# A change to a kernel

A Trainium2 kernel in raw Bass. Each change is traced through the code before it is run; then its result is given, and at the end why.

## The inputs

From the reference program:

~~~python
D_MODEL = 1024
BATCH = 1
SEQ = 256
DEPTH = 2
MEM_LEN = 256
HEAD_DIM = 64
N_SELF_HEADS = 12
N_KV_HEADS_SWA = 3
N_CROSS_HEADS = 4
SWA_WINDOW = 128
BLOCK = 128
ROPE_THETA = 10000.0
D_FF = 3584
N_EXPERTS = 8
TOP_K = 2
RMS_EPS = 1e-6
N_MIXERS = 2
MAX_START = 4096
SELF_W = N_SELF_HEADS * HEAD_DIM
KV_W_SWA = N_KV_HEADS_SWA * HEAD_DIM
CROSS_W = N_CROSS_HEADS * HEAD_DIM
IN_W_SWA = SELF_W + 2 * KV_W_SWA + CROSS_W
IN_W_SB = 3 * SELF_W + CROSS_W
MIX_W = SELF_W + CROSS_W
kernel_name = "hybrid_swa_stickbreak_memx_moe"
_drawn_inputs = setup_inputs
def setup_inputs(seed: int = 0) -> dict:
    key = jax.random.key(seed)
    ks = jax.random.split(key, 32)
    f32 = jnp.float32
    def nrm(k, shape, fan_in):
        return jax.random.normal(k, shape, f32) * (fan_in ** -0.5)
    def gain(k):
        return 1.0 + 0.05 * jax.random.normal(k, (D_MODEL,), f32)
    x = jax.random.normal(ks[0], (BATCH, SEQ, D_MODEL), f32)
    mem = jax.random.normal(ks[1], (BATCH, MEM_LEN, D_MODEL), f32)
    start = jax.random.randint(ks[2], (BATCH, 1), 0, MAX_START, dtype=jnp.int32)
    positions = start + jnp.arange(SEQ, dtype=jnp.int32)[None, :]
    return {
        "x": x,
        "mem": mem,
        "positions": positions,
        "l0_attn_pre_g": gain(ks[3]),
        "l0_mem_g": gain(ks[4]),
        "l0_w_in": nrm(ks[5], (D_MODEL, IN_W_SWA), D_MODEL),
        "l0_w_mem_kv": nrm(ks[6], (D_MODEL, 2 * CROSS_W), D_MODEL),
        "l0_sinks": 0.5 * jax.random.normal(ks[7], (N_SELF_HEADS,), f32),
        "l0_w_out": nrm(ks[8], (MIX_W, D_MODEL), MIX_W),
        "l0_attn_post_g": gain(ks[9]),
        "l0_ffn_pre_g": gain(ks[10]),
        "l0_w_gate": nrm(ks[11], (D_MODEL, D_FF), D_MODEL),
        "l0_w_up": nrm(ks[12], (D_MODEL, D_FF), D_MODEL),
        "l0_w_down": nrm(ks[13], (D_FF, D_MODEL), D_FF),
        "l0_ffn_post_g": gain(ks[14]),
        "l1_attn_pre_g": gain(ks[15]),
        "l1_mem_g": gain(ks[16]),
        "l1_w_in": nrm(ks[17], (D_MODEL, IN_W_SB), D_MODEL),
        "l1_w_mem_kv": nrm(ks[18], (D_MODEL, 2 * CROSS_W), D_MODEL),
        "l1_w_out": nrm(ks[19], (MIX_W, D_MODEL), MIX_W),
        "l1_attn_post_g": gain(ks[20]),
        "l1_ffn_pre_g": gain(ks[21]),
        "l1_w_router": nrm(ks[22], (D_MODEL, N_EXPERTS), D_MODEL),
        "l1_w_gate": nrm(ks[23], (N_EXPERTS, D_MODEL, D_FF), D_MODEL),
        "l1_w_up": nrm(ks[24], (N_EXPERTS, D_MODEL, D_FF), D_MODEL),
        "l1_w_down": nrm(ks[25], (N_EXPERTS, D_FF, D_MODEL), D_FF),
        "l1_ffn_post_g": gain(ks[26]),
    }
def setup_inputs(seed=0):
    import zlib
    import numpy as np
    out = dict(_drawn_inputs(seed))
    spreads = {}
    factors = {'l1_mem_g': 8.0}
    for name, (base, spread) in spreads.items():
        noise = np.random.default_rng([zlib.crc32(name.encode()), seed]).standard_normal(out[name].shape)
        drawn = base * np.exp(spread * noise) if base else spread * noise
        out[name] = __import__('jax').numpy.asarray(drawn.astype(out[name].dtype))
    for name, factor in factors.items():
        out[name] = (out[name] * factor).astype(out[name].dtype)
    return out
~~~

## The kernel

This version passes the check below. Parts that the changes do not touch are left out, as marked.

~~~python
from contextlib import ExitStack
import concourse.bass as bass
from concourse import mybir
P = 128
D = 1024
KD = D // P
S = 256
NT = S // P
HD = 64
NH = 12
NKV = 3
NC = 4
# ... lines 13 to 18 left out
NE = 8
CAP = 96
MAX_OVER = 2 * S // (CAP + 1)
MAX_JOBS = NE + MAX_OVER
# ... lines 23 to 94 left out
def trunk(nc, t):
    with ExitStack() as ctx:
# ... lines 97 to 131 left out
        before = work[:, P:2 * P]
# ... lines 133 to 150 left out
        wr = sb("wr", [P, KD, NE])
# ... lines 152 to 154 left out
        mask2 = sb("mask2", [P, NT, 2, NE])
        chosen = sb("chosen", [P, NT, NE])
        chosen_b = sb("chosen_b", [P, NT, NE], BF16)
        ones_b = sb("ones_b", [P, P], BF16)
        before_b = sb("before_b", [P, P], BF16)
        rank = sb("rank", [P, NT, NE])
        over = sb("over", [P, 4, NE])
        over_sel = sb("over_sel", [P, MAX_OVER, NE])
        junk8 = sb("junk8", [P, 16])
        slot_of = sb("slot_of", [P, NT, NE])
        second = rank
        third = top_v
        moved_by = sb("moved_by", [P, NE])
        expert_at = sb("expert_at", [P, NE])
# ... lines 169 to 370 left out
        def _(pe):
# ... lines 372 to 878 left out
            for tt in range(NT):
# ... lines 880 to 882 left out
                for k in range(KD):
                    ins = pe.matmul(bank(0, tt * NE, (tt + 1) * NE), xT[:, k, tt * P:(tt + 1) * P],
# ... lines 885 to 891 left out
            pe.matmul(bank(5, 0, NE), before_b[:, :], chosen_b[:, 0, :], start=True, stop=True)
            pe.matmul(bank(5, NE, 2 * NE), ones_b[:, :], chosen_b[:, 0, :], start=True, stop=False)
            pe.matmul(bank(5, NE, 2 * NE), before_b[:, :], chosen_b[:, 1, :], start=False, stop=True)
            pe.matmul(bank(5, 2 * NE, 3 * NE), ones_b[:, :], chosen_b[:, 0, :], start=True, stop=False)
            ins = pe.matmul(bank(5, 2 * NE, 3 * NE), ones_b[:, :], chosen_b[:, 1, :], start=False, stop=True)
# ... lines 897 to 909 left out
            last_job = pe.value_load(job_i[0:1, MAX_OVER + 1:MAX_OVER + 2], min_val=NE - 1, max_val=MAX_JOBS - 1)
            for b in range(8):
                pe.wait_ge(drained[b], bk.count[b])
            def expert_job(j, last):
# ... lines 914 to 917 left out
                def expert_cols(kind, blk):
                    w = FB_E[blk] // QUAD
                    b0 = 0 if kind == "g" else NGRP
                    for k in range(KD):
                        x = landed(kind, blk, k)
                        for g in range(NGRP):
                            for c in range(QUAD):
                                ins = pe.matmul(psum[G * c:G * c + G, b0 + g, 0:w], picked[:, k, G * g:G * g + G],
                                                x[:, w * c:w * c + w], start=(k == 0), stop=(k == KD - 1),
                                                skip_group_check=True)
                        ins.then_inc(eaten, 1)
                def expert_down(blk):
                    pe.wait_ge(turned_ok, 2 * j + blk + 1)
                    h = turned_e[blk].rearrange("p (g c s) -> p g c s", g=NGRP, s=G)
                    n = FB_E[blk] // P // 2
                    for i in range(n):
                        x = landed("d", blk, i).rearrange("p (c n) -> p c n", c=2)
                        first, final = blk == 0 and i == 0, blk == 1 and i == n - 1
                        for c in range(2):
                            for q, (hf, g) in enumerate(((0, 0), (0, 1), (0, 2), (1, 0))):
                                pe.matmul(psum[G * q:G * q + G, 6, :], h[:, g, 2 * i + c, :],
                                          x[:, c, hf * 512:(hf + 1) * 512], start=(first and c == 0),
                                          stop=(final and c == 1), skip_group_check=True)
                        for q, (g, c) in enumerate(((1, 0), (2, 0), (1, 1), (2, 1))):
                            ins = pe.matmul(psum[G * q:G * q + G, 7, :], h[:, g, 2 * i + c, :], x[:, c, 512:1024],
                                            start=first, stop=final, skip_group_check=True)
                        ins.then_inc(eaten, 1)
                def next_rows():
                    pe.wait_ge(rows_in, 16 * j + 16)
                    pe.wait_ge(gate_out, 2 * j + 2)
                    for k in range(KD):
                        ins = pe.transpose(bank(k // 4, k % 4 * CAP, (k % 4 + 1) * CAP),
                                           x_rows[0:CAP, k * P:(k + 1) * P], ident[0:CAP, 0:CAP])
                    ins.then_inc(x_full, 1)
                def turn_last():
                    pe.wait_ge(pick_last_ok, 1)
                    pe.wait_ge(gate_out, 2 * j + 2)
                    for tt in range(NT):
                        ins = pe.transpose(bank(0, tt * P, (tt + 1) * P), pick_last[:, tt, :], ident[:, :])
                    ins.then_inc(x_full, 1)
                pe.wait_ge(picked_ok, j + 1)
                expert_cols("g", 0)
                expert_cols("u", 0)
                pe.wait_ge(gate_out, 2 * j + 1)
                expert_cols("g", 1)
                pe.wait_ge(up_out, 2 * j + 1)
                expert_cols("u", 1)
                pe.wait_ge(y_out, j + 1)
                pe.wait_ge(y_mid, j + 1)
                expert_down(0)
                if last:
                    turn_last()
                else:
                    next_rows()
                expert_down(1)
                if not last:
                    return
                pe.wait_ge(pickT_ok, 1)
                def others(tt, first):
                    pe.wait_ge(whole_lo, tt + 1)
                    for hf in range(2):
                        b = 2 + 2 * tt + hf
                        for n, x in enumerate(whole):
                            ins = pe.matmul(bank(b), ident_r, x[:, tt, hf * 512:(hf + 1) * 512],
                                            start=(first and n == 0), stop=(not first and n == 1),
                                            skip_group_check=True)
                        if not first:
                            ins.then_inc(back_full, 1)
                def own(tt, first):
                    for hf in range(2):
                        b, cs = 2 + 2 * tt + hf, slice(hf * 512, (hf + 1) * 512)
                        pe.wait_ge(y_hi_ok, hf + 1)
                        pe.matmul(bank(b), pickT[0:CAP, tt, :], y_parts[0][0:CAP, cs],
                                  start=first, stop=False, skip_group_check=True)
                        pe.wait_ge(y_lo_ok, hf + 1)
                        ins = pe.matmul(bank(b), pickT[0:CAP, tt, :], y_parts[1][0:CAP, cs],
                                        start=False, stop=not first, skip_group_check=True)
                        if not first:
                            ins.then_inc(back_full, 1)
                others(0, True)
# ... lines 998 to 1004 stand in the diff
        def _(act):
            links = [0]
            def link(ins):
                links[0] += 1
                ins.then_inc(act_chain, 1)
                act.wait_ge(act_chain, links[0])
            def copy(label, out, src, scale=None):
                act.wait_ge(*bk.full(label))
                act.activation(out, src, ACT.Copy, scale=1.0 if scale is None else scale)\
                    .then_inc(bk.empty_sem(label), 1)
            def square_sum(norm, tt, out, src):
                act.activation(out, src, ACT.Square, accum_out=ssq[:, norm, tt:tt + 1]).then_inc(summed, 1)
            def drain_turned(tag, dst, tiles=range(NT)):
                for tt in tiles:
                    label = (tag, tt, 0)
                    copy(label, dst[:, 0:4, tt * P:(tt + 1) * P],
                         bank(bk.at[label][0]).rearrange("p (c s) -> p c s", c=4))
            def exps(u, i, layer, nk):
                K = nk * P
                if u >= 2 and u != UNITS1[0][0] and u != UNITS1[1][0]:
                    for b in range(2):
                        act.wait_ge(*bk.full(("pT", u - 2, b)))
                act.wait_ge(max_ok, u + 1)
                if layer == 0 and i < NKV:
                    act.activation(esink[:, u, :], esink[:, u, :], ACT.Exp)
                for b in range(2):
                    for s2 in range(2):
                        h = 2 * s2 + b
                        ins = act.activation(probs[:, u % 2, b, s2, 0:K], bank(2 * (u % 2) + b, s2 * K, (s2 + 1) * K),
                                             ACT.Exp, scale=SCALE, bias=nmax[:, u, h:h + 1],
                                             accum_out=psum_e[:, u, h:h + 1])
                    ins.then_inc(bk.empty_sem(("s", u, b)), 1)
            def turned_probs(u, nk):
                copy(("pT", u, 0), probsT(u)[:, 0, :, 0:nk, :],
                     bank(4).rearrange("p (h k q) -> p h k q", h=2, k=2)[:, :, 0:nk, :])
            def mixed(u, i, tt):
                copy(("o", u), mixT[:, 2 * i:2 * i + 2, tt * P:(tt + 1) * P],
                     bank(bk.at["o", u][0], 0, 256).rearrange("p (c s) -> p c s", c=2))
            def attend(units):
                for s in range(len(units) + 2):
                    if s >= 2:
                        u, keys = units[s - 2][0], units[s - 2][6]
                        nk = (keys[1] - keys[0]) // P
                        turned_probs(u, nk)
                    if s == 3:
                        copy(("qcT", 0), qcT, bank(7).rearrange("p (c s) -> p c s", c=2))
                    if s < len(units):
                        u, layer, i, keys = (units[s][x] for x in (0, 1, 2, 6))
                        exps(u, i, layer, (keys[1] - keys[0]) // P)
                    if s == 0:
                        for tt in range(NT):
                            queries_in("b", tt)
                    if s == len(units) + 1:
                        cut_high0(0)
                        cut_high0(1)
                    if s >= 2:
                        mixed(*(units[s - 2][x] for x in (0, 2, 3)))
            def raise_part(label, out, src):
                act.wait_ge(*bk.full(label))
                act.activation(out, src, ACT.Copy).then_inc(part_hi, 1)
            def cut_high(m, n, round_no, free):
                act.wait_ge(raw_full[n % RAW], round_no)
                if free is not None:
                    act.wait_ge(*free)
                act.activation(w_hi[:, m % CUT, :], raw[:, n % RAW, :], ACT.Copy).then_inc(hi_ok, 1)
            def cut_high0(m):
                n = FFN0 + m
                cut_high(m, n, 16 * (n // RAW + 1), cut_free[m - CUT] if m >= CUT else cut0_free[(7, 4, 5)[m]])
            def cut_high_in(i):
                n = 2 + i
                act.wait_ge(raw_full[n % RAW], 16 * (n // RAW + 1))
                if i >= CUT:
                    act.wait_ge(*cut0_free[(0, 1, 2, 3, 3)[i - CUT]])
                act.activation(cut0_parts(i)[0], cut0_raw(i), ACT.Copy).then_inc(hi_ok, 1)
            def raise_turned(tag, tt):
                for hf in range(2):
                    label = (tag, tt, hf)
                    raise_part(label, x_hi[:, 4 * hf:4 * hf + 4, tt * P:(tt + 1) * P],
                               bank(bk.at[label][0]).rearrange("p (c s) -> p c s", c=4))
            for norm in (MEM0, PRE0):
# ... lines 1085 to 1222 left out
            cut_high1st(8)
            queries(0)
            cut_high1st(9)
            stick_out(4)
            stick_out(5)
            log_terms(0, 1)
            cut_high1st(10)
            queries(1)
            cut_high1st(11)
            stick_exp(0)
            stick_exp(1)
            stick_out(0)
            stick_out(1)
            cut_high1st(12)
            log_terms(2, 3)
            cut_high1st(13)
            cut_high1st(14)
            stick_exp(2)
            stick_exp(3)
            stick_out(2)
            stick_out(3)
            def drain_rows(tt):
                for hf in range(2):
                    label = ("f1T", tt, hf)
                    copy(label, xT[:, 4 * hf:4 * hf + 4, tt * P:(tt + 1) * P],
                         bank(bk.at[label][0]).rearrange("p (c s) -> p c s", c=4))
            post_norm(POST1, 0, ("mix", 1), spare)
            pre_norm(FPRE1, 0, 4)
            post_norm(POST1, 1, ("mix", 1), spare)
            drain_rows(0)
            pre_norm(FPRE1, 1, 4)
            drain_rows(1)
            for tt in range(NT):
                act.wait_ge(rstd_ok, NORM_COUNT[FPRE1, tt])
                act.activation(rows[:, tt, :], xn[:, tt, :], ACT.Copy, scale=rstd[:, FPRE1, tt:tt + 1])\
                    .then_inc(rows_ok, 1)
            act.wait_ge(gap_ok, 1)
            act.activation(gate2[:, :, 1:2], gate2[:, :, 0:1], ACT.Exp).then_inc(gexp_ok, 1)
            copy(("pre-gather", 0), picked[:, 0:4, :], bank(4, 0, 4 * CAP).rearrange("p (k s) -> p k s", k=4))
            act.sem_inc(picked_ok, 1)
            act.sem_inc(y_out, 1)
            act.wait_ge(tables_ok, 1)
            last_job = act.value_load(job_i[0:1, MAX_OVER + 1:MAX_OVER + 2], min_val=NE - 1, max_val=MAX_JOBS - 1)
            def others_high(tt):
                act.wait_ge(whole_in[tt], 16)
                act.activation(whole[0][:, tt, :], part0[:, tt, :], ACT.Copy).then_inc(whole_hi, 1)
            def expert_job(j, last):
                def gate(blk):
                    w = FB_E[blk] // QUAD
                    act.wait_ge(eaten, NJP * j + piece_at["g", blk, KD - 1] + 1)
                    if blk == 1:
                        act.wait_ge(up_out, 2 * j + 1)
                    act.activation(act_e[:, 0:NGRP * w].rearrange("p (g c) -> p g c", g=NGRP),
                                   psum[:, 0:NGRP, 0:w], ACT.Silu).then_inc(gate_out, 1)
                gate(0)
                gate(1)
                act.wait_ge(x_full, j + 1)
                if last:
                    act.activation(ident_r, ident[:, :], ACT.Copy)
                    act.activation(pickT, bank(0, 0, 2 * P).rearrange("p (t s) -> p t s", t=NT), ACT.Copy)\
                        .then_inc(pickT_ok, 1)
                    act.wait_ge(eaten, NJP * j + piece_at["d", 1, 0])
                    others_high(0)
                    others_high(1)
                else:
                    act.activation(picked.rearrange("p (b k) s -> p b k s", b=2),
                                   psum[:, 0:2, 0:4 * CAP].rearrange("p b (k s) -> p b k s", k=4), ACT.Copy)\
                        .then_inc(picked_ok, 1)
                act.wait_ge(table_ok, 1)
                act.wait_ge(moved, 16 * j + TABLED)
                act.wait_ge(eaten, NJP * j + NJP)
                act.activation(y_low[G:2 * G, :], psum[2 * G:3 * G, 7, :], ACT.Copy)
                act.activation(y_low[2 * G:3 * G, :], psum[3 * G:4 * G, 7, :], ACT.Copy)
                act.activation(y_sb[0:G, 512:1024], psum[3 * G:4 * G, 6, :], ACT.Copy).then_inc(y_low_ok, 1)
                act.activation(y_sb[0:CAP, 0:512], psum[0:CAP, 6, :], ACT.Copy,
                               scale=gate_of[0:CAP, bass.ds(j, 1)]).then_inc(y_out, 1)
                if last:
                    act.wait_ge(y_out, j + 2)
                    for hf in range(2):
                        if hf == 1:
# ... lines 1303 to 1309 stand in the diff
                act.wait_ge(back_full, 2 * tt + 2)
                square_sum(FPOST1, tt, spare[:, tt, :],
                           psum[:, 2 + 2 * tt:4 + 2 * tt, :].rearrange("p a b -> p (a b)"))
        @block.vector
        def _(dve):
            links = [0]
            def link(ins):
                links[0] += 1
                ins.then_inc(dve_chain, 1)
                dve.wait_ge(dve_chain, links[0])
            def copy(label, out, src, scale=None):
                dve.wait_ge(*bk.full(label))
                ins = dve.tensor_copy(out, src) if scale is None else \
                    dve.tensor_scalar(out, src, scale, None, ALU.mult)
                ins.then_inc(bk.empty_sem(label), 1)
            def inverse_rms(norm, tt):
                dve.wait_ge(rstd_ok, NORM_COUNT[norm, tt])
            def gain_here(norm, tt):
                if tt == 0:
                    dve.wait_ge(gain_in[norm % NG], 16 * (norm // NG))
            def scale_rows(norm, tt, out, src):
                gain_here(norm, tt)
                inverse_rms(norm, tt)
                ins = dve.scalar_tensor_tensor(out=out, in0=src, scalar=rstd[:, norm, tt:tt + 1],
                                               in1=gains[:, norm % NG, :], op0=ALU.mult, op1=ALU.mult)
                ins.then_inc(scaled, 1)
                dve.wait_ge(scaled, NORM_COUNT[norm, tt])
            def drain_turned(tag, dst, tiles=range(NT)):
                for tt in tiles:
                    label = (tag, tt, 1)
                    copy(label, dst[:, 4:8, tt * P:(tt + 1) * P],
                         bank(bk.at[label][0]).rearrange("p (c s) -> p c s", c=4))
            def add_normed(norm, tt, out, src):
                dve.tensor_tensor(out[:, tt, :], src, gains[:, norm % NG, :], ALU.mult).then_inc(scaled, 1)
                dve.wait_ge(scaled, NORM_COUNT[norm, tt])
                inverse_rms(norm, tt)
                dve.scalar_tensor_tensor(out=hres[:, tt, :], in0=out[:, tt, :], scalar=rstd[:, norm, tt:tt + 1],
                                         in1=hres[:, tt, :], op0=ALU.mult, op1=ALU.add).then_inc(added, 1)
            def post_norm(norm, tt, labels, out):
                at = bk.at[labels + (tt, 0)][0]
                gain_here(norm, tt)
                dve.wait_ge(summed, NORM_COUNT[norm, tt])
                add_normed(norm, tt, out, psum[:, at:at + 2, :].rearrange("p a b -> p (a b)"))
                for hf in range(2):
                    dve.sem_inc(bk.empty_sem(labels + (tt, hf)), 1)
            def pre_norm(norm, tt, src):
                scale_rows(norm, tt, xn[:, tt, :], src[:, tt, :])
            def row_max(u, layer, i, tt, nk):
                K = nk * P
                for b in range(2):
                    dve.wait_ge(*bk.full(("s", u, b)))
                src = psum[:, 2 * (u % 2):2 * (u % 2) + 2, 0:2 * K].rearrange("p b (h k) -> p b h k", h=2)
                link(dve.tensor_reduce(nmax[:, u, :].rearrange("p (h b) -> p b h", b=2), src, AX.X, ALU.max))
                if layer == 0 and i < NKV:
                    link(dve.scalar_tensor_tensor(out=nmax[:, u, :], in0=nmax[:, u, :], scalar=-SCALE,
                                                  in1=nsinks[:, 4 * i:4 * i + 4], op0=ALU.mult, op1=ALU.min))
                    dve.tensor_tensor(esink[:, u, :], nmax[:, u, :], sinks[:, 4 * i:4 * i + 4], ALU.add)\
                        .then_inc(max_ok, 1)
                else:
                    dve.tensor_scalar(nmax[:, u, :], nmax[:, u, :], -SCALE, None, ALU.mult).then_inc(max_ok, 1)
            def normalise(u, layer, i, nk):
                for b in range(2):
                    dve.wait_ge(*bk.empty(("s", u, b)))
                if layer == 0 and i < NKV:
                    link(dve.tensor_tensor(psum_e[:, u, :], psum_e[:, u, :], esink[:, u, :], ALU.add))
                link(dve.reciprocal(recip[:, u, :], psum_e[:, u, :]))
                for b in range(2):
                    for s2 in range(2):
                        x = probs[:, u % 2, b, s2, 0:nk * P]
                        h = 2 * s2 + b
                        ins = dve.tensor_scalar(x, x, recip[:, u, h:h + 1], None, ALU.mult)
                ins.then_inc(norm_ok, 1)
            def turned_probs(u, nk):
                copy(("pT", u, 1), probsT(u)[:, 1, :, 0:nk, :],
                     bank(5).rearrange("p (h k q) -> p h k q", h=2, k=2)[:, :, 0:nk, :])
            def attend(units):
                for s in range(len(units) + 2):
                    if s < len(units):
                        u, layer, i, tt, keys = (units[s][x] for x in (0, 1, 2, 3, 6))
                        row_max(u, layer, i, tt, (keys[1] - keys[0]) // P)
# ... lines 1390 to 1619 left out
            logits = [bank(0, tt * NE, (tt + 1) * NE) for tt in range(NT)]
# ... lines 1621 to 1627 left out
            link(dve.tensor_tensor(mask2[:, :, :, :],
                                   iota_s[:, 0:NE].unsqueeze(1).unsqueeze(1).to_broadcast((P, NT, 2, NE)),
                                   top_i[:, :, 0:2].unsqueeze(3).to_broadcast((P, NT, 2, NE)), ALU.is_equal))
            dve.tensor_tensor(chosen_b[:, :, :], mask2[:, :, 0, :], mask2[:, :, 1, :], ALU.add)\
                .then_inc(chosen_ok, 1)
            link(dve.tensor_tensor(chosen[:, :, :], mask2[:, :, 0, :], mask2[:, :, 1, :], ALU.add))
            dve.tensor_tensor(gate2[:, :, 0:1], top_v[:, :, 1:2], top_v[:, :, 0:1], ALU.subtract).then_inc(gap_raw, 1)
            inverse_rms(FPRE1, NT - 1)
            dve.wait_ge(gap_raw, 1)
            dve.tensor_tensor(gate2[:, :, 0:1], gate2[:, :, 0:1], rstd[:, FPRE1, :].unsqueeze(2), ALU.mult)\
                .then_inc(gap_ok, 1)
            dve.wait_ge(*bk.full(("rank",)))
            dve.tensor_copy(over[:, 0, :], bank(5, 2 * NE, 3 * NE))
            dve.scalar_tensor_tensor(out=rank[:, :, :], in0=bank(5, 0, NT * NE).rearrange("p (t e) -> p t e", t=NT),
                                     scalar=1.0, in1=chosen[:, :, :], op0=ALU.add, op1=ALU.mult)\
                .then_inc(bk.empty_sem(("rank",)), 1)
            dve.wait_ge(*bk.empty(("rank",)))
            for tt in range(NT):
                ins = dve.tensor_scalar(pick[:, tt, :], iota_s[:, :], rank[:, tt, 0:1], -1.0, ALU.subtract,
                                        ALU.is_equal)
            ins.then_inc(pick_ok, 1)
            link(dve.tensor_scalar(slot_of[:, :, :], rank[:, :, :], -1.0, None, ALU.add))
            link(dve.tensor_scalar(over[:, 1, :], over[:, 0, :], float(CAP), None, ALU.is_gt))
            link(dve.scalar_tensor_tensor(out=over[:, 3, :], in0=over[:, 0, :], scalar=float(2 * CAP),
                                          in1=over[:, 1, :], op0=ALU.is_gt, op1=ALU.add))
            link(dve.tensor_tensor_scan(over[:, 2, :], ones[:, 0:NE], over[:, 3, :], 0.0, ALU.mult, ALU.add))
            for c in range(2):
                dve.tensor_scalar(job_f[:, MAX_OVER + c:MAX_OVER + c + 1], over[:, 2, NE - 1:NE], float(NE - c), None,
                                  ALU.add)
            link(dve.tensor_tensor(over_sel[:, :, :], over[:, 2, :].unsqueeze(1).to_broadcast((P, MAX_OVER, NE)),
                                   iota_s[:, 0:MAX_OVER].unsqueeze(2).to_broadcast((P, MAX_OVER, NE)), ALU.is_le))
            link(dve.tensor_reduce(job_f[:, 0:MAX_OVER], over_sel[:, :, :], AX.X, ALU.add))
            dve.tensor_copy(job_i[:, :], job_f[:, :]).then_inc(tables_ok, 1)
            copy(("pre-gather", 1), picked[:, 4:8, :], bank(5, 0, 4 * CAP).rearrange("p (k s) -> p k s", k=4))
            dve.sem_inc(y_mid, 1)
            dve.wait_ge(gexp_ok, 1)
            link(dve.tensor_scalar(gate2[:, :, 2:3], gate2[:, :, 1:2], 1.0, None, ALU.add))
            link(dve.reciprocal(gate2[:, :, 2:3], gate2[:, :, 2:3]))
            link(dve.tensor_tensor(gate2[:, :, 3:4], gate2[:, :, 1:2], gate2[:, :, 2:3], ALU.mult))
            dve.tensor_copy(entry[:, :, :, 2:3].bitcast(F32), gate2[:, :, 2:4].unsqueeze(3))
            dve.wait_ge(slots_ok, 1)
            for tt in range(NT):
                for c in range(2):
                    ins = dve.scalar_tensor_tensor(out=junk8[:, 0:NE], in0=slot_of[:, tt, :], scalar=1.0,
                                                   in1=mask2[:, tt, c, :], op0=ALU.mult, op1=ALU.mult,
                                                   accum_out=row_f[:, tt, c:c + 1])
                    link(ins)
            dve.tensor_copy(row_i[:, :, :], row_f[:, :, :]).then_inc(entries_ok, 1)
            dve.wait_ge(tables_ok, 1)
            last_job = dve.value_load(job_i[0:1, MAX_OVER + 1:MAX_OVER + 2], min_val=NE - 1, max_val=MAX_JOBS - 1)
            def others_low(tt):
                dve.wait_ge(whole_hi, tt + 1)
                dve.tensor_tensor(whole[1][:, tt, :], part0[:, tt, :],
                                  whole[0][:, tt, :].bitcast(F32), ALU.subtract).then_inc(whole_lo, 1)
            def expert_job(j, last):
                def hidden(blk):
                    w = FB_E[blk] // QUAD
                    x = hid_e[:, 0:NGRP * w]
                    if blk == 1:
                        dve.wait_ge(turned_ok, 2 * j + 1)
                    dve.wait_ge(gate_out, 2 * j + blk + 1)
                    dve.wait_ge(eaten, NJP * j + piece_at["u", blk, KD - 1] + 1)
                    dve.tensor_tensor(x.rearrange("p (g c r) -> p g c r", g=NGRP, r=G),
                                      act_e[:, 0:NGRP * w].rearrange("p (g r c) -> p g c r", g=NGRP, r=G),
                                      psum[:, NGRP:2 * NGRP, 0:w].rearrange("p g (r c) -> p g c r", r=G),
                                      ALU.mult).then_inc(up_out, 1)
                    dve.wait_ge(up_out, 2 * j + blk + 1)
                    dve.transpose(turned_e[blk], x).then_inc(turned_ok, 1)
                hidden(0)
                hidden(1)
                if last:
                    for tt in range(NT):
                        others_low(tt)
                dve.wait_ge(table_ok, 1)
                dve.wait_ge(y_low_ok, j + 1)
                for g in (1, 2):
                    ins = dve.tensor_tensor(y_sb[G * g:G * g + G, 512:1024], psum[G * (g - 1):G * g, 7, :],
                                            y_low[G * g:G * g + G, :], ALU.add)
                ins.then_inc(y_mid, 1)
                dve.wait_ge(y_mid, j + 2)
                dve.tensor_scalar(y_sb[0:CAP, 512:1024], y_sb[0:CAP, 512:1024], gate_of[0:CAP, bass.ds(j, 1)], None,
                                  ALU.mult).then_inc(y_rows, 1)
                if last:
                    for hf in range(2):
                        cs = slice(hf * 512, (hf + 1) * 512)
# ... lines 1713 to 1719 stand in the diff
            for tt in range(NT):
                dve.wait_ge(summed, NORM_COUNT[FPOST1, tt])
                dve.tensor_tensor(part1[:, tt, :], psum[:, 2 + 2 * tt:4 + 2 * tt, :].rearrange("p a b -> p (a b)"),
                                  gains[:, FPOST1 % NG, :], ALU.mult).then_inc(scaled, 1)
                dve.wait_ge(scaled, NORM_COUNT[FPOST1, tt])
                inverse_rms(FPOST1, tt)
                for lo, hi in STORES[tt]:
                    dve.scalar_tensor_tensor(out=hres[:, tt, lo:hi], in0=part1[:, tt, lo:hi],
                                             scalar=rstd[:, FPOST1, tt:tt + 1], in1=hres[:, tt, lo:hi],
                                             op0=ALU.mult, op1=ALU.add).then_inc(added, 1)
        @block.gpsimd
        def _(pool):
            links = [0]
            def link(ins):
                links[0] += 1
                ins.then_inc(pool_chain, 1)
                pool.wait_ge(pool_chain, links[0])
            def load_gain(n):
                g = t[NORMS[n]].rearrange("(a d) -> a d", a=1).to_broadcast((P, D))
                pool.dma_start(gains[:, n % NG, :], g).then_inc(gain_in[n % NG], 16)
            def where(m, lo, cmp, fill, step, ch):
                x = m[:, lo:lo + P]
                return pool.affine_select(out=x, in_=x, compare_op=cmp, fill=fill, base=0, pattern=[[step, P]],
                                          channel_multiplier=ch)
            def inverse_rms(norm, tt):
                x = rstd[:, norm, tt:tt + 1]
                pool.wait_ge(summed, NORM_COUNT[norm, tt])
                link(pool.tensor_scalar(x, ssq[:, norm, tt:tt + 1], 1.0 / D, EPS, ALU.mult, ALU.add))
                pool.tensor_tensor(x, x, mhalf[:, 0:1], ALU.pow).then_inc(rstd_ok, 1)
            pool.memset(ones[:, :], 1.0).then_inc(ones_ok, 1)
            pool.memset(mhalf[:, :], -0.5)
            link(pool.memset(ident[:, :], 0.0))
            where(ident, 0, ALU.not_equal, 1.0, -1, 1).then_inc(ident_ok, 1)
            for tt in range(NT):
                inverse_rms(MEM0, tt)
            for m, val in ((upper_neg, 0.0), (ones_neg, -1.0), (before, 0.0),
                           (band, 0.0), (clamp, 0.0), (halfpi, TWO_PI / 4)):
                pool.memset(m[:, :], val)
            for i in range(HD // 2):
                pool.memset(invf[:, i:i + 1], THETA ** (-2.0 * i / HD))
            link(pool.iota(iota_i, pattern=[[1, P]], base=0, channel_multiplier=0))
            pool.tensor_copy(iota_s[:, :], iota_i)
            pool.memset(blank[:, :, :], 0)
            pool.memset(entry[:, :, :, :], 0)
            link(pool.iota(goal_of[:, :], pattern=[[0, NJ]], base=SLOTS, channel_multiplier=1))
            link(pool.tensor_copy(blank[:, :, 1:2], goal_of[:, :].unsqueeze(2)))
            link(pool.iota(row_i[:, :, :], pattern=[[P, NT], [0, 2]], base=0, channel_multiplier=1))
            link(pool.tensor_copy(entry[:, :, :, 0:1], row_i[:, :, :].unsqueeze(3)))
            link(pool.iota(row_i[:, :, :], pattern=[[P, NT], [S, 2]], base=0, channel_multiplier=1))
            link(pool.tensor_copy(entry[:, :, :, 1:2], row_i[:, :, :].unsqueeze(3)))
            pool.dma_start(table.rearrange("(j p) f -> p j f", p=P), blank[:, :, :]).then_inc(blank_ok, 16)
            for tt in range(NT):
                inverse_rms(PRE0, tt)
            where(upper_neg, 0, ALU.is_gt, -1.0, 1, -1)
            where(before, 0, ALU.is_ge, 1.0, -1, 1)
            where(band, 0, ALU.is_gt, NEG, 1, -1)
            where(band, P, ALU.is_ge, NEG, -1, 1)
            link(where(clamp, 0, ALU.is_ge, BIG, -1, 1))
            pool.tensor_copy(ones_b[:, :], ones[:, :])
            pool.tensor_copy(ident_b[:, :], ident[:, :])
            pool.tensor_copy(band_b[:, :], band)
            link(pool.tensor_copy(before_b[:, :], before[:, :]))
            pool.sem_inc(consts, 1)
            def expert_rows():
                pool.wait_ge(tables_ok, 1)
                pool.tensor_scalar(expert_at[:, :], iota_s[:, 0:NE], float(P), None, ALU.mult)
                link(pool.tensor_tensor(moved_by[:, :], over[:, 2, :], over[:, 3, :], ALU.subtract))
                for tt in range(NT):
                    pool.tensor_scalar(second[:, tt, :], slot_of[:, tt, :], float(CAP), None, ALU.is_ge)
                    pool.tensor_scalar(third[:, tt, :], slot_of[:, tt, :], float(2 * CAP), float(P - CAP),
                                       ALU.is_ge, ALU.mult)
                link(pool.tensor_scalar(moved_by[:, :], moved_by[:, :], float(P), float(NE * P - CAP),
                                        ALU.mult, ALU.add))
                link(pool.tensor_tensor(moved_by[:, :], moved_by[:, :], expert_at[:, :], ALU.subtract))
                for tt in range(NT):
                    pool.tensor_tensor(second[:, tt, :], second[:, tt, :], moved_by[:, :], ALU.mult)
                    ins = pool.tensor_tensor(slot_of[:, tt, :], slot_of[:, tt, :], expert_at[:, :], ALU.add)
                link(ins)
                link(pool.tensor_tensor(second[:, :, :], second[:, :, :], third[:, :, :], ALU.add))
                pool.tensor_tensor(slot_of[:, :, :], slot_of[:, :, :], second[:, :, :], ALU.add).then_inc(slots_ok, 1)
# ... lines 1800 to 1823 left out
                n_jobs = pool.value_load(job_i[0:1, MAX_OVER:MAX_OVER + 1], min_val=NE, max_val=MAX_JOBS)
                pool.wait_ge(cleared, 16 * (SLOTS // P))
                with pool.Fori(0, n_jobs - 1) as j:
# ... lines 1827 to 1865 left out
        def _(sp):
# ... lines 1867 to 1908 left out
            with sp.Fori(1, NE) as j:
# ... lines 1910 to 1913 left out
            n_jobs = sp.value_load(job_i[0:1, MAX_OVER:MAX_OVER + 1], min_val=NE, max_val=MAX_JOBS)
            with sp.If(n_jobs > NE):
                with sp.Fori(NE, n_jobs) as j:
                    e = sp.value_load(job_i[0:1, bass.ds(j - NE, 1)], min_val=0, max_val=NE - 1)
# ... lines 1918 to 1948 left out
~~~

## The check

Each version is built for the chip and then run in the instruction-level simulator with its race detector on. The run must end, and the outputs must be finite and agree with the reference within bounds. A version can fail by a data race, a semaphore race, a deadlock, NaN or inf, wrong values, a read of memory that it has not written, or a refusal by the build. The simulator fills memory that was never written with NaN and refuses most reads of bytes that still belong to an earlier tile.

## Change 1, to the kernel above

~~~diff
--- before.py
+++ after.py
@@ -998,7 +998,9 @@
                 own(0, False)
                 own(1, True)
                 others(1, False)
-            with pe.Fori(0, last_job) as j:
+            for j in range(NE - 1):
+                expert_job(j, False)
+            with pe.Fori(NE - 1, last_job) as j:
                 expert_job(j, False)
             expert_job(last_job, True)
         @block.scalar
@@ -1303,7 +1305,9 @@
                             act.wait_ge(y_rows, j + 1)
                         cs = slice(hf * 512, (hf + 1) * 512)
                         act.activation(y_parts[0][0:CAP, cs], y_sb[0:CAP, cs], ACT.Copy).then_inc(y_hi_ok, 1)
-            with act.Fori(0, last_job) as j:
+            for j in range(NE - 1):
+                expert_job(j, False)
+            with act.Fori(NE - 1, last_job) as j:
                 expert_job(j, False)
             expert_job(last_job, True)
             for tt in range(NT):
@@ -1713,7 +1717,9 @@
                         dve.wait_ge(y_hi_ok, hf + 1)
                         dve.tensor_tensor(y_parts[1][0:CAP, cs], y_sb[0:CAP, cs], y_parts[0][0:CAP, cs].bitcast(F32),
                                           ALU.subtract).then_inc(y_lo_ok, 1)
-            with dve.Fori(0, last_job) as j:
+            for j in range(NE - 1):
+                expert_job(j, False)
+            with dve.Fori(NE - 1, last_job) as j:
                 expert_job(j, False)
             expert_job(last_job, True)
             gain_here(FPOST1, 0)
~~~

### Trace

1. The diff, hunk by hunk.
- PE: `with pe.Fori(0, last_job)` becomes a Python loop over j = 0..6 (`NE - 1` = 7), then `pe.Fori(NE - 1, last_job)`. It touches PSUM banks 0 to 7, `picked`, `x_rows`, and the semaphores `eaten`, `x_full`, `gate_out`, `up_out`, `turned_ok`.
- ACT: the same split. It touches `act_e`, `picked`, `y_low`, `y_sb`, and `gate_out`, `picked_ok`, `y_low_ok`, `y_out`.
- DVE: the same split. It touches `hid_e`, `turned_e`, `y_sb`, and `up_out`, `turned_ok`, `y_mid`, `y_rows`.
- GpSimd and SP keep their own loops.

2. Set of jobs. `last_job` is loaded with `min_val=NE - 1, max_val=MAX_JOBS - 1`. `MAX_OVER = 2 * S // (CAP + 1)` = 512 // 97 = 5, so `MAX_JOBS` = 13 and `last_job` lies in 7..12. Before: jobs 0..last_job-1, then the last. After: 0..6, then 7..last_job-1, then the last. With `last_job` = 9 that is 0..6, 7, 8, then 9. With 7 it is 0..6, nothing, then 7. If the loop skips an empty range, each engine runs the same jobs in the same order.

3. Is `last_job` at least 7 at run time? DVE adds `over[:, 2, NE - 1:NE]` to `float(NE - c)`. For c = 1 that is 7 plus the running sum of over-capacity counts, which are not negative. No static job is surplus.

4. First trips on the semaphores. At j = 0 PE waits `picked_ok` ≥ 1, given by `act.sem_inc(picked_ok, 1)`. Down waits `y_out` ≥ 1 and `y_mid` ≥ 1, each primed once. ACT waits `eaten` at `NJP * 0 + piece_at[...] + 1`. DVE's `hidden(0)` needs `gate_out` ≥ 1, and `hidden(1)` needs `turned_ok` ≥ 1. These are the values that the register j = 0 gave.

5. Middle trip j = 3. PE waits `picked_ok` ≥ 4: one primer plus the non-last copies of jobs 0, 1 and 2. `gate_out` ≥ 7 frees gate block 1, and `y_out` ≥ 4 is one primer plus three jobs. Job 6 issues `next_rows` with `rows_in` ≥ 16·6 + 16 = 112 and fills `picked` for job 7. Job 7 then waits `picked_ok` ≥ 8: primer plus jobs 0..6. The handover from static copies to the loop keeps its counts.

6. Do the repeated emissions carry trace-time state? In the printed bodies, the increments are on fixed semaphores and the waits are functions of j. Neither `link` nor `bk` is called inside the three printed `expert_job` bodies. The body was already emitted twice, once in the loop and once as the last job. The start of PE's body, where `landed` would be defined, is left out.

7. Operands under an integer j. `gate_of[0:CAP, bass.ds(j, 1)]` becomes a fixed [96, 1] column: column 3 for j = 3, a scalar at an SBUF fp32 position. The waits become integer immediates. Partition starts and shapes do not depend on j, so no engine or memory rule changes.

8. PSUM hazards. Bank 6 is read by ACT after `eaten` ≥ `NJP * j + NJP`; the next job's down writes it only after `y_out` and `y_mid` ≥ j + 2. Gate block 1 of the next job overwrites banks only after `gate_out`, and up block 1 after `up_out`. The `y_mid` increment is on the second add; VectorE's queue is strict FIFO. Faster issue without a back edge removes no wait.

9. Does `Fori` skip an empty range? Formerly the start was 0 with an end of at least 7, so these three loops were never empty. Now start = end = 7 when no expert exceeds 96 rows. 512 picks over 8 experts average 64, so that case is quite possible. SP's extra loop, `Fori(NE, n_jobs)`, sits inside `with sp.If(n_jobs > NE)`, which may show that an empty loop is not skipped. The Trainium skill does not say.

10. If the body did run once, PE would do job 7 as non-last and wait in `next_rows` for `rows_in` ≥ 128. GpSimd's loop stops at `n_jobs - 1` = 7 trips; if each adds 16, the total is 112 and PE hangs. Most lines of that GpSimd loop are left out. With overflow the range is not empty and the question falls away.

11. Weighing. Counts, job order, operands and bank guards hold in every printed line. The riskiest point is the possibly empty `Fori(NE - 1, last_job)`; ordinary loop semantics close it, and the `sp.If` guard leaves a doubt that would appear as a hang. The riskiest access is job 7's read of `picked` after static job 6, closed by `pe.wait_ge(picked_ok, j + 1)`. A pass is forecast, with a deadlock as the alternative.

Verdict before the run: it passes the check (chance of passing: 64 in 100).

### Result

The version deadlocked.

~~~text
DeadlockException: Deadlock detected!
simulate(): machine quiescent with 12 timeline(s) still parked — deadlock:
  The program has branches, so an instruction said to be still to come may never run.
  Core 0: PE is stuck at I-7749 (RegisterAlu, just before kernel.py:949): rows_in (Sem173) is 112 and must be >= 128. Everything found on this core that adds to it has run; PL I-10530 (DMACopy, kernel.py:1837) is the last in program order.
  Core 0: DVE is stuck at I-10195 (TensorTensor, kernel.py:1708): y_low_ok (Sem193) is 7 and must be >= 8. ACT I-9243 (Activation, kernel.py:1298) would add 1, but comes 5 instructions after I-9231, where ACT is stuck; 1 more instruction would add to it.
  Core 0: SP is stuck at I-11449 (DMACopy, kernel.py:1935): added (Sem143) is 6 and must be >= 7. DVE I-10257 (TensorScalarPtr, kernel.py:1733) w
~~~

## Trying a fix

Step 10 found this, on the doubt in step 9: PE holds `rows_in` at 112 and needs 128, so `Fori(NE - 1, last_job)` ran for an empty range. DVE's 7 against 8 on `y_low_ok` is job 7 too. A guard like SP's keeps all seven static jobs.

~~~diff
--- before.py
+++ after.py
@@ -1001,6 +1001,7 @@
             for j in range(NE - 1):
                 expert_job(j, False)
-            with pe.Fori(NE - 1, last_job) as j:
-                expert_job(j, False)
+            with pe.If(last_job > NE - 1):
+                with pe.Fori(NE - 1, last_job) as j:
+                    expert_job(j, False)
             expert_job(last_job, True)
         @block.scalar
@@ -1308,6 +1309,7 @@
             for j in range(NE - 1):
                 expert_job(j, False)
-            with act.Fori(NE - 1, last_job) as j:
-                expert_job(j, False)
+            with act.If(last_job > NE - 1):
+                with act.Fori(NE - 1, last_job) as j:
+                    expert_job(j, False)
             expert_job(last_job, True)
             for tt in range(NT):
@@ -1720,6 +1722,7 @@
             for j in range(NE - 1):
                 expert_job(j, False)
-            with dve.Fori(NE - 1, last_job) as j:
-                expert_job(j, False)
+            with dve.If(last_job > NE - 1):
+                with dve.Fori(NE - 1, last_job) as j:
+                    expert_job(j, False)
             expert_job(last_job, True)
             gain_here(FPOST1, 0)
~~~

With `last_job` = 7 all three engines skip the loop, and job 7 runs once, as the last, without waiting on `rows_in`. Its `picked_ok` ≥ 8 is met by the primer and seven copies. With a larger `last_job` the loop runs as before. The new risk is the branch itself: `If` is printed only for SP, and a left-out part of the body might not suit it. That weighs little. Chance of passing: 86 in 100.

The patched version passed the check.

The run confirms the cause: the guard alters the program only at `last_job` = 7, so the pass shows that the drawn case is the empty range. The patch cures the fault and gives up none of the seven static jobs. The guarded loop was skipped, so its trips for larger `last_job` are untested, as are the three hunks singly and the patched version on a chip. No other printed `Fori` can be empty unguarded.

## Why change 1 failed

The rule is that this `Fori` does not skip an empty range: its body is entered at the start value, as the runs bear out. How often it would repeat they do not show, since PE never left that trip. Before the change, a start of 0 under `min_val=NE - 1` kept the range non-empty. Run on a chip (not run), the same built branches would wait on an increment that never comes; the Trainium skill's hang guide lists unsatisfiable waits as a cause.

The trace in hindsight. Step 11 went wrong: "ordinary loop semantics close it". Python's reading of an empty range was assumed for a hardware loop.

Step 9 had already posed the right question, and had quoted `with sp.If(n_jobs > NE):`, a guard that, by the printed lines, would be needless if `sp.Fori(NE, n_jobs)` skipped an empty range; the lines that follow the loop's start are left out. That printed line should have outweighed the assumption.

Step 10 computed the failure and left only its condition open. Its "With overflow the range is not empty" did not apply, because the run had no overflow.

Step 2's "With 7 it is 0..6, nothing, then 7" is false: the loop body was entered as a non-last job 7, and PE stuck there. Its identity of job sets holds for `last_job` above 7, but at 7 it rests on the stated condition that an empty loop is skipped, which is false. Step 11's claim that counts and job order hold falls with it at `last_job` = 7, where the extra trip's wait on `rows_in` has no increment to meet it. The wait counts in steps 4 and 5 recount correctly.

To carry over. Compare the start of a `Fori` that has a register bound with the smallest value the bound can take, here its `min_val`; peeling off first trips raises the start. Where the range can be empty, put the loop under an `If`, as SP does, and do not assume that the empty loop is skipped.
